# A change to a kernel

A Trainium2 kernel in Tile. Each change is traced through the code before it is run; then its result is given, and at the end why.

## The inputs

From the reference program:

~~~python
D_MODEL = 1024
BATCH = 1
SEQ = 512
DEPTH = 2
N_MIXERS = 2
N_S5_LAYERS = (DEPTH + 1) // 2
N_ATTN_LAYERS = DEPTH // 2
S5_GROUP = 16
S5_GROUPS = D_MODEL // S5_GROUP
S5_STATE = 64
S5_DT_MIN = 1e-3
S5_DT_MAX = 1e-1
S5_EIG_CLIP = -1e-4
ATTN_HEAD_DIM = 64
ATTN_HEADS = D_MODEL // (2 * ATTN_HEAD_DIM)
Q_BLOCK = 128
REL_BUCKETS = 32
REL_MAX_DIST = 128
D_FF = 2816
CONV_WIDTH = 3
NORM_EPS = 1e-6
SUBLN_EPS = 1e-5
kernel_name = "hybrid_s5_diffattn_convffn_encoder"
_drawn_inputs = setup_inputs
def setup_inputs(seed: int = 0) -> dict:
    key = jax.random.key(seed)
    ks = jax.random.split(key, 32)
    nA, nB = N_S5_LAYERS, N_ATTN_LAYERS
    G, P, C = S5_GROUPS, S5_STATE, S5_GROUP
    D, F, dh = D_MODEL, D_FF, ATTN_HEAD_DIM
    nrm = jax.random.normal
    f32 = jnp.float32
    lam_im_base = jnp.pi * jnp.arange(P, dtype=f32)
    return {
        "x": nrm(ks[0], (BATCH, SEQ, D), f32),
        "rel_bias": 0.5 * nrm(ks[1], (REL_BUCKETS, ATTN_HEADS), f32),
        "norm_mix_g": 1.0 + 0.02 * nrm(ks[2], (DEPTH, D), f32),
        "norm_ffn_g": 1.0 + 0.02 * nrm(ks[3], (DEPTH, D), f32),
        "final_norm_g": 1.0 + 0.02 * nrm(ks[4], (D,), f32),
        "s5_lambda_re": -0.5 + 0.01 * nrm(ks[5], (nA, 2, G, P), f32),
        "s5_lambda_im": lam_im_base + 0.01 * nrm(ks[6], (nA, 2, G, P), f32),
        "s5_log_step": jax.random.uniform(ks[7], (nA, 2, G), f32,
                                          minval=math.log(S5_DT_MIN), maxval=math.log(S5_DT_MAX)),
        "s5_b_re": nrm(ks[8], (nA, 2, G, P, C), f32) * (0.5 / C) ** 0.5,
        "s5_b_im": nrm(ks[9], (nA, 2, G, P, C), f32) * (0.5 / C) ** 0.5,
        "s5_c_re": nrm(ks[10], (nA, 2, G, C, P), f32) * (0.5 / P) ** 0.5,
        "s5_c_im": nrm(ks[11], (nA, 2, G, C, P), f32) * (0.5 / P) ** 0.5,
        "s5_d": nrm(ks[12], (nA, D), f32),
        "s5_glu_w": nrm(ks[13], (nA, D, D), f32) * D ** -0.5,
        "s5_glu_b": 0.01 * nrm(ks[14], (nA, D), f32),
        "attn_w_qkv": nrm(ks[15], (nB, D, 3 * D), f32) * D ** -0.5,
        "attn_lambda_q1": 0.1 * nrm(ks[16], (nB, dh), f32),
        "attn_lambda_k1": 0.1 * nrm(ks[17], (nB, dh), f32),
        "attn_lambda_q2": 0.1 * nrm(ks[18], (nB, dh), f32),
        "attn_lambda_k2": 0.1 * nrm(ks[19], (nB, dh), f32),
        "attn_subln_g": 1.0 + 0.02 * nrm(ks[20], (nB, 2 * dh), f32),
        "attn_w_o": nrm(ks[21], (nB, D, D), f32) * D ** -0.5,
        "ffn_w_up": nrm(ks[22], (DEPTH, D, 2 * F), f32) * D ** -0.5,
        "ffn_conv_w": nrm(ks[23], (DEPTH, CONV_WIDTH, 2 * F), f32) * CONV_WIDTH ** -0.5,
        "ffn_conv_b": 0.01 * nrm(ks[24], (DEPTH, 2 * F), f32),
        "ffn_w_down": nrm(ks[25], (DEPTH, F, D), f32) * F ** -0.5,
    }
def setup_inputs(seed=0):
    import zlib
    import numpy as np
    out = dict(_drawn_inputs(seed))
    spreads = {}
    factors = {'norm_ffn_g': 2.976,
     'final_norm_g': 24.284,
     's5_lambda_re': 200.0,
     's5_glu_b': 8.0,
     'attn_subln_g': 84.306,
     'ffn_conv_b': 4.931,
     's5_lambda_im': 24.32,
     's5_log_step': 25.515,
     's5_b_re': 33.728,
     's5_b_im': 33.56,
     's5_c_re': 33.704,
     's5_c_im': 33.4}
    for name, (base, spread) in spreads.items():
        noise = np.random.default_rng([zlib.crc32(name.encode()), seed]).standard_normal(out[name].shape)
        drawn = base * np.exp(spread * noise) if base else spread * noise
        out[name] = __import__('jax').numpy.asarray(drawn.astype(out[name].dtype))
    for name, factor in factors.items():
        out[name] = (out[name] * factor).astype(out[name].dtype)
    return out
~~~

## The kernel

This version passes the check below. Parts that the changes do not touch are left out, as marked.

~~~python
import math
from contextlib import ExitStack
import numpy as np
import concourse.bass as bass
import concourse.tile as tile
from concourse import mybir
from concourse._compat import with_exitstack
F32 = mybir.dt.float32
F32R = mybir.dt.float32r
I32 = mybir.dt.int32
AF = mybir.ActivationFunctionType
ALU = mybir.AluOpType
# ... lines 13 to 28 left out
NVEC = 393
@with_exitstack
def trunk(ctx, tc, xs, xt, sp, bx, cx, sv, vec, lamv, biasw, wglu, wup, wdn, wv, wqk, wo, out):
    nc = tc.nc
    V, S, G, PE, SY = nc.vector, nc.scalar, nc.gpsimd, nc.tensor, nc.sync
    def pool(name, bufs, side=None, space=None):
        kw = dict(name=name, bufs=bufs, reuse_waits="tile")
        if side:
            kw["side"] = side
        if space:
            kw["space"] = space
        return tc.alloc_tile_pool(**kw)
    ctx.enter_context(tc.manual_schedule())
    const = pool("const", 1, "left")
    hup = pool("hup", 1, "left")
    ap_ = pool("arena", 4, "left")
    def arena(dt, shape, name):
        return ap_.tile(shape, dt, tag="A", name=name)
    u = hup.tile([128, 64, 64], F32, tag="hu", name="u")
    s5c = pool("s5c", 1, "left")
# ... lines 49 to 52 left out
    vect = const.tile([128, NVEC], F32, name="vect")
    izp = pool("iz", 1, "left")
    IZ = izp.tile([128, 64, 2, 2, 32], F32, name="IZ")
    syp = pool("syp", 4, "left")
    cpool = pool("cpool", 1, "right")
# ... lines 58 to 60 left out
    vs = pool("vs", 1, "right")
    sq = arena(F32, [128, 4096], "sq")
    tsc = arena(F32, [128, 4096], "tsc")
    bxt = arena(F32, [128, 2, 2048], "bxt")
# ... lines 65 to 71 left out
    SY.dma_start(out=vect, in_=vec)
# ... lines 73 to 79 left out
    S.activation(warm, ones, AF.Sin)
    units = [(wglu[i], 2048) for i in range(4)]
    def ffn_units(l):
        us = [(wup[l, j], 2048) for j in range(12)]
        us += [(wdn[l, m], 1408) for m in range(8)]
        us += [(wup[l, j], 2048) for j in range(12, 22)]
        us += [(wdn[l, 8 + m], 1408) for m in range(8)]
        return us
    units += ffn_units(0)
    units += [(wv[i], 1024) for i in range(8)]
# ... lines 90 to 95 stand in the diff
        def dma(self):
            i = self.nd
            if i < len(units):
                src, n = units[i]
                r = self.rawp.tile([128, 2048], F32, tag="raw", name=f"raw{i}")
# ... lines 101 to 130 stand in the diff
        for _ in range(iters):
            V.tensor_tensor(tmp, dst, dst, op=ALU.mult)
            if V is G:
                V.tensor_tensor(tmp, tmp, src, op=ALU.mult)
                V.tensor_scalar(tmp, tmp, -0.5, 1.5, op0=ALU.mult, op1=ALU.add)
                V.tensor_tensor(dst, dst, tmp, op=ALU.mult)
                continue
            V.scalar_tensor_tensor(tmp, tmp, -0.5, src, op0=ALU.mult, op1=ALU.mult)
            V.scalar_tensor_tensor(dst, tmp, 1.5, dst, op0=ALU.add, op1=ALU.mult)
    def chains(*gens):
        live = list(gens)
        while live:
            for g in list(live):
                try:
                    next(g)
# ... lines 146 to 157 left out
    def squares(i0, i1):
        for i in range(i0, i1):
            S.activation(sq[:, 1024 * i:1024 * i + 1024], uf[:, 1024 * i:1024 * i + 1024], AF.Square)
        for i in range(2 * i0, 2 * i1):
            PE.matmul(ssp, lhsT=bd, rhs=sq[:, 512 * i:512 * i + 512], start=(i == 0), stop=(i == 7))
    squares(0, 2)
    def gain(g0, g1):
        for gi in range(g0, g1):
            S.activation(u[:, gi], u[:, gi], AF.Copy, scale=gnu[:, gi:gi + 1])
    def ugain(c):
        ug = u[:, 8 * c:8 * c + 8]
        G.tensor_tensor(ug, ug, gnu[:, 8 * c:8 * c + 8].unsqueeze(2).to_broadcast([128, 8, 64]), op=ALU.mult)
    NGA = 40
    lre, lim, lst = spt[:, 0], spt[:, 1], spt[:, 2]
    def vexp(dst, z):
# ... lines 173 to 175 left out
        V.tensor_scalar(n, z, LOG2E, MAGIC, op0=ALU.mult, op1=ALU.add)
        yield
        V.tensor_scalar(n, n, MAGIC, None, op0=ALU.subtract)
# ... lines 179 to 183 left out
        V.tensor_scalar(p, r, EXP_C[7], None, op0=ALU.mult)
# ... lines 185 to 188 left out
        V.tensor_scalar(r.bitcast(I32), n, 127.0, 8388608.0, op0=ALU.add, op1=ALU.mult)
        yield
        V.scalar_tensor_tensor(dst, p, 1.0, r, op0=ALU.add, op1=ALU.mult)
        yield
    step, mag, ang, nn, rr, sh, cs, sn, zz = (tmp() for _ in range(9))
    nr, den, q1, q2, q3, q4 = (tmp() for _ in range(6))
# ... lines 195 to 197 left out
        V.tensor_tensor(q1, lre, lre, op=ALU.mult)
        yield
        V.tensor_tensor(q2, lim, lim, op=ALU.mult)
        yield
        V.tensor_tensor(den, q1, q2, op=ALU.add)
# ... lines 203 to 205 left out
    def ch_ang():
        V.tensor_tensor(ang, step, lim, op=ALU.mult)
# ... lines 208 to 210 left out
        V.tensor_scalar(nn, nn, MAGIC, None, op0=ALU.subtract)
# ... lines 212 to 219 left out
        S.activation(sh, rr, AF.Sin, scale=0.5)
# ... lines 221 to 225 left out
        V.tensor_tensor(cs, sh, sh, op=ALU.mult)
        yield
        V.tensor_scalar(cs, cs, -2.0, 1.0, op0=ALU.mult, op1=ALU.add)
        yield
    def ch_mag():
        V.tensor_tensor(zz, step, lre, op=ALU.mult)
# ... lines 232 to 241 left out
    V.tensor_tensor(PRh[:, 1], mag, cs, op=ALU.mult)
# ... lines 243 to 245 left out
    def cmul(orr, oi, ar, ai, br, bi, n, alt=0, V=V):
        v = [m[:, 0:64 * n] for m in (gbuf if V is G else mbuf[4 * alt:4 * alt + 4])]
        if n > 1:
            v = [m.rearrange("p (k d) -> p k d", d=64) for m in v]
        V.tensor_tensor(v[0], ar, br, op=ALU.mult)
        yield
        V.tensor_tensor(v[1], ai, bi, op=ALU.mult)
        yield
        V.tensor_tensor(v[2], ar, bi, op=ALU.mult)
        yield
        V.tensor_tensor(v[3], ai, br, op=ALU.mult)
        yield
        V.tensor_tensor(orr, v[0], v[1], op=ALU.subtract)
        yield
        V.tensor_tensor(oi, v[2], v[3], op=ALU.add)
# ... lines 261 to 270 left out
        V.tensor_tensor(q1, nr, lre, op=ALU.mult)
# ... lines 272 to 274 left out
        V.tensor_tensor(q2, nr, lim, op=ALU.mult)
        yield
        V.tensor_tensor(q1, q1, q3, op=ALU.add)
        yield
        V.tensor_tensor(q4, q4, q2, op=ALU.subtract)
# ... lines 280 to 297 left out
        for _ in range(3):
# ... lines 299 to 308 left out
    def ftab(g4):
        f = F[g4] = ps1.tile([128, 2, 2, 8, 16], F32, tag="F", name="F", bufs=2)
        for dr in range(2):
            for ti, tab in enumerate((FRh, FIh)):
                src = tab[64 * dr:64 * dr + 64, :, g4 * 16:g4 * 16 + 16]
                if dr == 0:
                    src = src[:, ::-1]
                for ri in range(2):
                    dst = f[64 * ri:64 * ri + 64, dr, ti]
# ... lines 318 to 325 left out
        G.tensor_tensor(ub, ub, rst.unsqueeze(1).to_broadcast([128, 8, 64]), op=ALU.mult)
# ... lines 327 to 346 left out
    W = []
    def wbuild():
        for c in range(16):
            b4, hf, dr = c // 4, c // 2 % 2, c % 2
# ... lines 351 to 353 left out
            dst = W[b4][:, dr, hf * 8:hf * 8 + 8]
# ... lines 355 to 364 left out
            else:
                for i in range(2):
                    wa = ps2.tile([128, 4, 8, 16], F32, tag="yp", name="wa", bufs=6)
                    part = slice(4 * i, 4 * i + 4)
# ... lines 369 to 424 left out
    def vmul2(b, vb):
# ... lines 426 to 433 left out
        else:
            kfix(6)
            for q in range(2):
                part = slice(4 * q, 4 * q + 4)
                V.tensor_tensor(vb2[:, part], bc(Yb, dr * 64 + p2 * 8)[:, part], tab[:, part], op=ALU.mult)
                V.tensor_tensor(vb[:, part], vb[:, part], vb2[:, part], op=ALU.add)
    def kfix(p2):
        kq, kp = kqs[p2], kpst.pop(p2)
# ... lines 442 to 446 left out
    acc = [s5c.tile([128, 2, 32], F32, name=f"acc{i}") for i in range(2)]
# ... lines 448 to 468 left out
    for b in range(16):
# ... lines 470 to 475 left out
        for q in range(2):
            if b < 16:
                last = b == 15 and q == 1
# ... lines 479 to 487 left out
        if b == 15:
# ... lines 489 to 492 left out
            in_mm(15, vtt.pop(15))
        if b < 16:
# ... lines 495 to 497 left out
            for q in range(2):
                for i in range(4):
                    dg = d0 + q * 4 + i
                    PE.matmul(
# ... lines 502 to 514 left out
            for _ in range(4):
                next(fgen, None)
            for _ in range((0, 4, 4, 2, 2, 2, 0, 0, 2, 2, 2, 2, 2, 2)[b] if b < 14 else 0):
                next(tgen, None)
        if dr == 1 and p2 > 0:
            kt(p2 - 1, kqs.pop(p2 - 1))
        for _ in range(WOPS.get(b, 0)):
            next(wgen)
    def toeplitz():
        kfix(7)
        kt(7, kqs.pop(7))
        vs.release()
        ps1.release()
        tp = pool("tp", 1, "left")
# ... lines 529 to 533 left out
        return tp, TT, pool("ps2", 1, space=PSUM), pool("w2p", 1, "right")
    yb = {}
    def intra(bk):
        yp = ps2.tile([128, 4, 8, 16], F32, tag="yp", name="yp", bufs=6)
        yb[bk] = yp
        for pl in range(4):
            for e in range(2):
                gi = (bk * 4 + pl) * 2 + e
                PE.matmul(yp[64 * e:64 * e + 64, pl], lhsT=u[:, gi], rhs=TT[:, :, gi], start=(pl == 0), stop=False,
                          skip_group_check=True)
# ... lines 544 to 546 left out
    def out_half(bk, half, dr):
        yp = yb[bk]
        j0 = 32 * half
        for pl in range(4):
            pr = bk * 4 + pl
            for e in range(2):
                gl = (pr % 8) * 2 + e
                r0 = 64 * e + j0
                PE.matmul(yp[r0:r0 + 32, pl], lhsT=IZ[:, j0:j0 + 32, dr, e, pr], rhs=W[pr // 8][:, dr, gl],
                          start=False, stop=True, skip_group_check=True, tile_position=(0, r0))
    S.activation(warm, ones, AF.Gelu_apprx_tanh)
    LS = 4
    def states(St, b8, dr, lo, hi, eng):
        for e in range(2):
            for ri in range(2):
                src = St[64 * e:64 * e + 64, lo:hi, dr, ri]
                if dr == 0:
                    dst = IZ[64 * ri:64 * ri + 64, b8 + lo:b8 + hi, dr, e]
                else:
                    dst = IZ[64 * ri:64 * ri + 64, 64 - b8 - hi:64 - b8 - lo, dr, e]
                    src = src[:, ::-1]
                (V.tensor_copy if eng is V else S.copy)(dst, src)
    def wchunk():
        for _ in range(3):
            next(wgen)
    plan = {}
    for at_s, kind, bk in EV:
        f = {"w": wchunk, "i": lambda bk=bk: intra(bk), "y": lambda bk=bk: S.copy(ys[:, bk], yb.pop(bk)), "f": lambda bk=bk: out_half(bk, 0, 0),
             "b": lambda bk=bk: out_half(bk, 1, 1)}[kind]
        plan.setdefault(at_s, []).append(f)
    for s in range(64):
# ... lines 578 to 584 left out
        cur = St[:, sl]
        if s < 63:
# ... lines 587 to 592 left out
            def prod(dr, st):
                V.tensor_tensor(prd[dr], st[:, dr].unsqueeze(1).to_broadcast([128, 2, 2, 32]), cft[dr], op=ALU.mult)
            def plus(dr, s):
                V.tensor_tensor(acc[dr], prd[dr][:, 0], IZ[:, s if dr == 0 else 63 - s, dr], op=ALU.add)
            def upd(dr):
                V.tensor_tensor(nx[:, dr], prd[dr][:, 1, ::-1], acc[dr], op=ALU.add)
            if s == 0:
                for f in (lambda: prod(0, cur), lambda: prod(1, cur), lambda: plus(0, 0), lambda: upd(0),
                          lambda: prod(0, nx), lambda: plus(0, 1), lambda: plus(1, 0), lambda: upd(1)):
# ... lines 602 to 604 left out
            for dr in dirs:
                prod(dr, cur)
            for dr in dirs:
                plus(dr, s)
            for dr in range(2):
                upd(dr)
        if s == 59:
            for dr in range(2):
                states(St, 56, dr, 0, LS, S)
        if sl == 7:
            for dr in range(2):
                states(St, s - 7, dr, LS if s == 63 else 0, 8, V if s == 63 and dr == 1 else S)
            St = Sn
    tp.release()
# ... lines 619 to 625 stand in the diff
    def ghl(m):
        i = (m % 4) * 2 + m // 4
        t = gx[i // 4]
        return t[:, i % 4, 0], t[:, i % 4, 1]
    Yt = {}
    def out_fin(bk):
        if bk in ASIDE:
            yb[bk] = psc.tile([128, 4, 8, 16], F32, tag="st"[bk], name="yf", bufs=1)
        yp = yb[bk]
        for pl in range(4):
            pr = bk * 4 + pl
            for dr in range(2):
                for e in range(2):
                    j0 = 32 * (1 - dr)
                    r0 = 64 * e + j0
                    PE.matmul(yp[r0:r0 + 32, pl], lhsT=IZ[:, j0:j0 + 32, dr, e, pr],
                              rhs=W[pr // 8][:, dr, (pr % 8) * 2 + e], start=bk in ASIDE and pl == 0, stop=True,
                              skip_group_check=True, tile_position=(0, r0))
        if bk % 2 == 0:
            Yt[bk // 2] = syp.tile([128, 8, 8, 16], F32, tag="yy", name="Y")
        y = yb.pop(bk)
# ... lines 647 to 651 left out
    def chan(blk):
        Y = Yt.pop(blk)
        if gx[blk // 2] is None:
            gx[blk // 2] = arena(F32R, [128, 4, 2, 512], f"gx{blk}")
        g = gx[blk // 2][:, 2 * (blk % 2):2 * (blk % 2) + 2].rearrange("p e i (j t) -> p i e j t", t=8)
        for hf in range(2):
            tr = ps2.tile([128, 2, 64, 4], F32, tag="yp", name="tr", bufs=6)
            for t in range(4):
                PE.transpose(tr[:, :, :, t].rearrange("p e j -> p (e j)"),
                             Y[:, 4 * hf + t].rearrange("p r c -> p (r c)"), ident)
            for e in range(2):
                ghi, glo = (g[:, i, e, :, 4 * hf:4 * hf + 4] for i in range(2))
                (S.copy if hf == 0 else V.tensor_copy)(ghi, tr[:, e])
                V.tensor_tensor(glo, tr[:, e], ghi.bitcast(F32), op=ALU.subtract)
    ws.split(0, eng=G)
    ws.split(1, eng=G)
# ... lines 668 to 671 left out
        if i > 0:
            chan(border[i - 1])
    chan(border[3])
    h = hup.tile([128, 8, 512], F32, tag="hu", name="h")
    for i in range(2):
        SY.dma_start(out=h[:, 4 * i:4 * i + 4], in_=xt[:, 2048 * i:2048 * i + 2048].rearrange("p (m t) -> p m t", t=512))
    ps2.release()
    psc.release()
    syp.release()
    izp.release()
# ... lines 682 to 688 stand in the diff
        PE.matmul(ps, lhsT=wh, rhs=xh, start=first, stop=False)
        PE.matmul(ps, lhsT=wh, rhs=xl, start=False, stop=False)
        PE.matmul(ps, lhsT=wl, rhs=xh, start=False, stop=last)
    ssum = [None]
    pend = []
    def settle():
        for f in pend:
            f()
        pend.clear()
    def norm_part(m, gcol, first, split=True):
        settle()
        if split:
            gc = vect[:, gcol + m:gcol + m + 1]
            S.activation(xhi[:, m], h[:, m], AF.Copy, scale=gc)
            pend.append(lambda: V.scalar_tensor_tensor(
                xlo[:, m], h[:, m], gc, xhi[:, m].bitcast(F32), op0=ALU.mult, op1=ALU.subtract))
        sqt = wk.tile([128, 512], F32, tag="sqt", name="sqt", bufs=2)
        S.activation(sqt, h[:, m], AF.Square)
        if first:
            ssum[0] = wk.tile([128, 512], F32, tag="ssum", name="ssum", bufs=1)
            G.tensor_copy(ssum[0], sqt)
        else:
            G.tensor_tensor(ssum[0], ssum[0], sqt, op=ALU.add)
    def rstd_stat(src, n, eps, V=V):
        st = psd[0].tile([128, 512], F32, tag="aux", name="st", bufs=1)
        for q in range(4):
            PE.matmul(st[:, q:q + 1], lhsT=src[:, 128 * q:128 * q + 128], rhs=ones, start=True, stop=True)
        t3 = wk.tile([128, 3, 4], F32, tag="t3", name="t3", bufs=2)
        if V is G:
            S.activation(t3[:, 0], st[:, 0:4], AF.Copy, bias=eps, scale=1.0 / n)
# ... lines 719 to 722 left out
    def rstd_bcast(rt, n):
        rp = psd[0].tile([128, 512], F32, tag="aux", name="rp", bufs=1)
        for q in range(4):
            PE.matmul(rp[:, 128 * q:128 * q + 128], lhsT=rt[:, q:q + 1].to_broadcast([128, 128]), rhs=ident,
# ... lines 727 to 730 left out
    psd[0] = pool("ps3", 1, space=PSUM)
    gl = pool("glu", 1, "left")
    lamt = gl.tile([128, 4, 64], F32, name="lamt")
    S.dma_start(out=lamt, in_=lamv)
# ... lines 735 to 741 left out
    V.tensor_tensor(nlam, lsum[:, 3:4], lsum[:, 2:3], op=ALU.subtract)
    V.tensor_scalar(nlam, nlam, -LAMBDA_INIT, None, op0=ALU.add)
    gsub = const.tile([128, 1], F32, name="gsub")
    V.tensor_scalar(gsub, vect[:, C_SUB:C_SUB + 1], 1.0 - LAMBDA_INIT, None, op0=ALU.mult)
    hb = gl.tile([128, 8], F32, name="hb")
    V.tensor_scalar(hb, vect[:, C_GLUB:C_GLUB + 8], 0.5, None, op0=ALU.mult)
    korder = [k for b in border for k in (b, b + 4)]
    gsum = []
    def gate_sum(m):
        gsum.append(gl.tile([128, 512], F32, tag="gs", name="gs", bufs=2))
        G.tensor_tensor(gsum[-1], *(x.bitcast(F32) for x in ghl(m)), op=ALU.add)
    gate_sum(0)
    for un in range(4):
        wh, wl = ws.start()
        if un == 0:
            ws.split(0, "h")
        for ml in range(2):
            m = 2 * un + ml
            gs = gsum.pop()
            if m < 7:
                gate_sum(m + 1)
            ps = psd[0].tile([128, 512], F32, tag="mm", name="ps", bufs=6)
            for ki, k in enumerate(korder):
                ghi, glo = ghl(k)
                o = (ml * 8 + k) * 128
                mm3(ps, wh[:, o:o + 128], wl[:, o:o + 128], ghi, glo, ki == 0, ki == 7)
            th = gl.tile([128, 512], F32, tag="th", name="th", bufs=2)
            S.activation(th, ps, AF.Tanh, bias=hb[:, m:m + 1], scale=0.5)
            ws.split(ml, "l")
            V.scalar_tensor_tensor(th, th, 1.0, gs, op0=ALU.add, op1=ALU.mult)
            V.scalar_tensor_tensor(h[:, m], th, 0.5, h[:, m], op0=ALU.mult, op1=ALU.add)
            if m < 7:
                ws.split(1 - ml, "h")
            norm_part(m, C_FFN0, m == 0)
# ... lines 776 to 797 stand in the diff
        def conv(j, gv, tb, cw, acc):
            V.scalar_tensor_tensor(acc, tb[:, 0:512], cw[0], acc, op0=ALU.mult, op1=ALU.add)
            V.scalar_tensor_tensor(acc, tb[:, 2:514], cw[2], acc, op0=ALU.mult, op1=ALU.add)
            if gv == 0:
                S.activation(acc, acc, AF.Silu)
# ... lines 803 to 815 stand in the diff
            for f in todo:
                f()
        def upmm(w, gv, k, ps):
            o = (gv * 8 + k) * 128
            mm3(ps, w[0][:, o:o + 128], w[1][:, o:o + 128], xhi[:, k], xlo[:, k], k == 0, k == 7)
        def up(j):
            w = ws.start()
            if j == 0:
                ws.split(0)
                pss = [psd[0].tile([128, 512], F32, tag="mm", name="ps", bufs=6) for _ in range(2)]
                for k in range(10):
                    for gv in range(2):
                        o = (gv * 8 + k) * 128
                        if k < 8:
                            PE.matmul(pss[gv], lhsT=w[0][:, o:o + 128], rhs=xhi[:, k], start=k == 0, stop=False)
                            PE.matmul(pss[gv], lhsT=w[0][:, o:o + 128], rhs=xlo[:, k], start=False, stop=False)
                    for gv in range(2):
                        o = (gv * 8 + k - 2) * 128
                        if k > 1:
                            PE.matmul(pss[gv], lhsT=w[1][:, o:o + 128], rhs=xhi[:, k - 2], start=False, stop=k == 9)
                ws.split(1)
                state["first"] = pss, rstd_stat(ssum[0], D, 1e-6)
                return
            for gv in range(2):
                ws.split(gv, "h")
                ps = psd[0].tile([128, 512], F32, tag="mm", name="ps", bufs=6)
                for k in range(8):
                    upmm(w, gv, k, ps)
                    if j == 1 and gv == 0 and k == 5:
                        ws.split(0, "l")
                        pss, rt = state["first"]
                        state["rb"] = rstd_bcast(rt, D)
                        evac(0, 0, pss[0])
                        evac(0, 1, pss[1])
# ... lines 850 to 873 stand in the diff
            sq = {}
            gc = [vect[:, next_gcol + m:next_gcol + m + 1] for m in range(8)]
            def stat(c, src, first, last):
                for q in range(2 * c, 2 * c + 2):
                    PE.matmul(st[:, q:q + 1], lhsT=src(q), rhs=ones, start=first and q == 0, stop=last,
                              skip_group_check=True)
            def newton(c):
                stat(c, lambda q: sq[c][:, 128 * (q % 2):128 * (q % 2) + 128], False, True)
                t3 = sq["t", c] = wk.tile([128, 3, 4], F32, tag="t3", name="t3", bufs=2)[:, :, 0:2]
                V.tensor_scalar(t3[:, 0], st[:, 2 * c:2 * c + 2], 1.0 / D, 1e-6, op0=ALU.mult, op1=ALU.add)
                rsqrt(t3[:, 1], t3[:, 0], t3[:, 2])
            def scale(c):
                cs = slice(256 * c, 256 * c + 256)
                rp = psd[0].tile([128, 512], F32, tag="mm", name="rp", bufs=6)[:, 0:256]
                for q in range(2):
                    PE.matmul(rp[:, 128 * q:128 * q + 128], lhsT=sq["t", c][:, 1, q:q + 1].to_broadcast([128, 128]),
# ... lines 890 to 893 left out
                for m in (0, 1, 5, 2, 3, 6, 4, 7) if c == 0 else range(8):
                    if m == 7:
                        V.scalar_tensor_tensor(hg[:, m, cs], h[:, m, cs], gc[m], rp, op0=ALU.mult, op1=ALU.mult)
                    elif c == 0 and m in (5, 6):
                        G.tensor_tensor(hg[:, m, cs], hg[:, m, cs], rb, op=ALU.mult)
                    else:
                        V.tensor_tensor(hg[:, m, cs], hg[:, m, cs], rp, op=ALU.mult)
                for i, (a, b) in enumerate(((0, 2), (2, 4), (4, 6), (6, 7), (7, 8)) if c else ((0, 2), (2, 4), (4, 6), (6, 8))):
                    (S if c and i % 2 else SY).dma_start(out=outv[:, a:b, cs], in_=hg[:, a:b, cs])
            for c in range(2):
                cs = slice(256 * c, 256 * c + 256)
                for m in (6, 7):
                    if c == 0:
                        w[m] = ws.start()
                        if m == 6:
                            ws.split(0)
# ... lines 910 to 927 stand in the diff
                        G.tensor_tensor(ssum[0][:, cs], ssum[0][:, cs], sq[c], op=ALU.add)
                        S.activation(hg[:, m, cs], h[:, m, cs], AF.Copy, scale=gc[m])
            newton(1)
            scale(1)
        for j in range(12):
            up(j)
# ... lines 934 to 939 stand in the diff
        settle()
        fp.release()
    ffn(0, C_MIX1)
    psd[0].release()
    at = pool("attn", 1, "left")
    psd[0] = pool("ps4", 1, space=PSUM)
    def bank(tag, name):
        return psd[0].tile([128, 512], F32, tag=tag, name=name, bufs={"sc": 3, "tr": 1, "pj": 2, "pv": 1, "aux": 1}[tag])
    vsl = [arena(F32R, [128, 4, 2, 512], f"v{i}") for i in range(2)]
    for eh in range(2):
        vps = [bank(t, "vps") for t in (("sc", "sc", "sc", "tr"), ("pj", "pj", "pv", "sc"))[eh]]
        for un in range(4):
            wh, wl = ws.start()
            ws.split(0)
            ws.split(1)
            for kl in range(2):
                k = un * 2 + kl
                for q in range(4):
                    xh, xl = xhi[:, k, 128 * q:128 * q + 128], xlo[:, k, 128 * q:128 * q + 128]
                    wk_h, wk_l = wh[:, kl * 512:kl * 512 + 512], wl[:, kl * 512:kl * 512 + 512]
                    PE.matmul(vps[q], lhsT=xh, rhs=wk_h, start=(k == 0), stop=False)
                    PE.matmul(vps[q], lhsT=xh, rhs=wk_l, start=False, stop=False)
                    PE.matmul(vps[q], lhsT=xl, rhs=wk_h, start=False, stop=(k == 7))
# ... lines 963 to 968 left out
        for q in range(4):
            hi, lo = vsl[eh][:, q, 0], vsl[eh][:, q, 1]
            S.activation(hi, vps[q], AF.Copy, scale=rtk[:, q:q + 1])
            V.scalar_tensor_tensor(lo, vps[q], rtk[:, q:q + 1], hi.bitcast(F32), op0=ALU.mult, op1=ALU.subtract)
# ... lines 973 to 985 left out
    def proj(hd, which):
        st = {}
        def evac(ps):
# ... lines 989 to 993 left out
            rows = (slice(0, 64), slice(64, 128))
            for c in range(2):
                S.activation(t[rows[c], 2 * which + c], tq[rows[c]], AF.Copy)
            def low():
                for c in range(2):
                    V.tensor_tensor(t[rows[1 - c], c] if which == 0 else t[rows[c], 4], tq[rows[c]],
                                    t[rows[c], 2 * which + c].bitcast(F32), op=ALU.subtract)
            lows.append(low)
# ... lines 1002 to 1004 left out
        def part(k0):
            def f():
                if k0 == 0:
                    st["w"] = ws.start()
                    st["ps"] = bank("pj", "pj")
                if k0 % 4 == 0:
                    ws.split(k0 // 4, eng=G)
                wh, wl = st["w"]
                for k in range(k0, k0 + 2):
                    mm3(st["ps"], wh[:, k * 128:k * 128 + 128], wl[:, k * 128:k * 128 + 128], xhi[:, k], xlo[:, k],
                        k == 0, k == 7)
                if k0 == 6:
                    post.append(lambda: evac(st["ps"]))
            return f
        return [part(k0) for k0 in (0, 2, 4, 6)]
    ot = {}
    wop = {}
    def owt(hf, m):
        un = 2 * hf + m // 4
        if un not in wop:
            wop[un] = ws.start()
        return wop[un]
    def osum(hf, m, ps, ks):
        wh, wl = owt(hf, m)
        for k in ks:
            o = ((m % 4) * 4 + k) * 128
            mm3(ps, wh[:, o:o + 128], wl[:, o:o + 128], ot[hf][:, k, 0], ot[hf][:, k, 1], k == 0, k == 3)
    def oadd(hf, m, ps, first=False):
        V.tensor_tensor(h[:, m], ps, h[:, m], op=ALU.add)
        if hf == 1:
            norm_part(m, C_FFN1, first)
    def ofull(hf, m):
        def f():
            ps = bank("pj", "po")
            osum(hf, m, ps, range(4))
            oadd(hf, m, ps)
            if m % 2 == 0:
                ws.split(m % 4 // 2, eng=G)
# ... lines 1043 to 1047 left out
    def scores(i):
# ... lines 1049 to 1051 left out
        pss = [bank("sc", "sc") for _ in range(2)]
        for c in range(2):
            PE.matmul(pss[c], lhsT=t[:, c, 128 * q:128 * q + 128], rhs=t[:, 2 + c], start=True, stop=False)
        for c in range(2):
            r = slice(64 * c, 64 * c + 64)
            PE.matmul(pss[c], lhsT=t[r, c, 128 * q:128 * q + 128], rhs=t[r, 4], start=False, stop=True)
        sc[i] = []
        for c in range(2):
            s = at.tile([128, 512], F32, tag=f"s{c}", name="s", bufs=3 - c)
            V.tensor_tensor_reduce(s, pss[c], biases[hd][:, 384 - 128 * q:896 - 128 * q], op0=ALU.add, op1=ALU.max,
                                   scale=1.0, scalar=-3.0e38, accum_out=mx[:, c:c + 1])
            sc[i].append(s)
# ... lines 1064 to 1072 left out
        S.activation(sc[i][1], sc[i][1], AF.Copy, scale=mx[:, 7:8])
    def norm2(i):
        s0, s1 = sc.pop(i)
        V.scalar_tensor_tensor(s0, s0, mxs.pop(i)[:, 6:7], s1, op0=ALU.mult, op1=ALU.add)
        pds[i] = s0
    ptt = arena(F32R, [128, 4, 2, 512], "pt")
    def transp(i):
        pd = pds.pop(i)
        q = i % 4
        ps = bank("tr", "ptp").rearrange("p (k t) -> p k t", t=128)
        for kt in range(4):
            PE.transpose(ps[:, kt], pd[:, 128 * kt:128 * kt + 128], ident)
        hi, lo = ptt[:, :, 0, 128 * q:128 * q + 128], ptt[:, :, 1, 128 * q:128 * q + 128]
        S.activation(hi, ps, AF.Copy)
        return lambda: V.tensor_tensor(lo, ps, hi.bitcast(F32), op=ALU.subtract)
    pvs = {}
    def pv(hd):
        ps = bank("pv", "pvp")
        for kt in range(4):
            c0 = 128 * (hd % 4)
            vh, vl = (vsl[hd // 4][:, kt, i, c0:c0 + 128] for i in range(2))
            mm3(ps, vh, vl, ptt[:, kt, 0], ptt[:, kt, 1], kt == 0, kt == 3)
# ... lines 1095 to 1099 left out
    def sub2(hd):
        ps, _, rt = pvs.pop(hd)
        rb = rstd_bcast(rt, 128)
        pvs[hd] = (ps, rb)
    def sub3(hd):
        ps, rb = pvs.pop(hd)
        tq = wk.tile([128, 512], F32, tag="sqt", name="tq", bufs=2)
        V.scalar_tensor_tensor(tq, ps, gsub, rb, op0=ALU.mult, op1=ALU.mult)
        if hd % 4 == 0:
            ot[hd // 4] = arena(F32R, [128, 4, 2, 512], f"o{hd}")
        o = ot[hd // 4]
        S.activation(o[:, hd % 4, 0], tq, AF.Copy)
        post.insert(0, lambda: V.tensor_tensor(o[:, hd % 4, 1], tq, o[:, hd % 4, 0].bitcast(F32), op=ALU.subtract))
# ... lines 1113 to 1124 left out
    def fl(n=1):
        for _ in range(n):
            if fill:
                fill.pop()()
    fl(6)
    for i in range(32):
# ... lines 1131 to 1140 left out
        lo = transp(i - 2) if i >= 2 and not late else None
# ... lines 1142 to 1144 left out
        if lo:
            lo()
# ... lines 1147 to 1161 left out
    def part(m, tag, ks=range(3)):
        if m not in pp:
            pp[m] = bank(tag, "po")
# ... lines 1165 to 1171 left out
    part(0, "sc", (0, 1))
    part(1, "sc", (0, 1))
    transp(31)()
    ws.split(0)
    ws.split(1)
    part(0, "sc", (2,))
    part(1, "sc", (2,))
    pv(7)
    part(2, "sc")
    sub1(7, V)
    part(3, "tr")
    part(4, "pj", (0,))
    sub2(7)
    part(4, "pj", (1, 2))
    part(5, "pj")
    sub3(7)
    flush()
    for n, m in enumerate(range(8)):
        if m not in pp:
            part(m, ("pj", "pv", "sc")[m - 5])
        osum(1, m, pp[m], [3])
        oadd(1, m, pp[m], n == 0)
        if m == 3:
            ws.split(0, "h")
            ws.split(1, "h")
            ws.split(0, "l")
        elif m == 4:
            ws.split(1, "l")
    settle()
# ... lines 1201 to 1212 stand in the diff
    ws.rawp.release()
    ap_.release()
    hup.release()
    const.release()
def _buckets():
    rel = np.arange(-511, 512)
    n = np.abs(rel)
    nf = np.maximum(n, 1).astype(np.float32)
    large = 8 + (np.log(nf / np.float32(8)) / np.float32(math.log(128 / 8)) * np.float32(8)).astype(np.int32)
    large = np.minimum(large, 15)
# ... lines 1223 to 1300 left out
~~~

## The check

Each version is built for the chip and then run in the instruction-level simulator with its race detector on. The run must end, and the outputs must be finite and agree with the reference within bounds. A version can fail by a data race, a semaphore race, a deadlock, NaN or inf, wrong values, a read of memory that it has not written, or a refusal by the build. The simulator fills memory that was never written with NaN and refuses most reads of bytes that still belong to an earlier tile. Tile gives a tile its slot at its first write; tiles of one tag take their slots in the order in which the code first writes them, while other ready work may be reordered; a deadlock over slots is found when the kernel is built. The race detector takes semaphore waits and drains, with what follows from them, as order. Queue order serves between TensorE's matmuls and transposes, except in the row-tile case below; on another engine it does not order a compute instruction's write after an earlier compute instruction's read, whatever the distance. It also counts as data races, when nothing orders them, two engines on one PSUM bank and 32-partition quadrant, reads included; two matmuls from different row tiles of one tiling mode into one bank and quadrant; and two Pool instructions in which different Q7 cores both read or both write the same 16 partitions, the cores being counted from each operand's start partition. A wait on an engine's compute instruction covers its earlier compute instructions. Most reads of SBUF or PSUM bytes last written under another tensor's name are refused, padding included.

## Change 1, to the kernel above

~~~diff
--- before.py
+++ after.py
@@ -90,6 +90,60 @@
     units += [(wqk[h // 2, h % 2], 1024) for h in range(16)]
     units += [(wo[i], 2048) for i in range(4)]
     units += ffn_units(1)
+    f1 = 4 + 38 + 8 + 16 + 4
+    pair_at = {4 + o + m for o in (12, 30) for m in (0, 2, 4, 6)} | {f1 + 12 + m for m in (0, 2, 4, 6)}
+    pair_at |= {f1 + 30 + m for m in (0, 2, 4)}
+    class Cols:
+        def __init__(self):
+            self.parts = []
+        def __getitem__(self, key):
+            c = key[1]
+            t, c0 = next((t, c0) for t, c0, c1 in self.parts if c0 <= c.start < c1)
+            return t[:, c.start - c0:c.stop - c0]
+    class Pair:
+        def __init__(self, ws, i):
+            self.ws, self.i = ws, i
+            self.hl = {}
+        def view(self, r, odd=None):
+            raw = self.ws.raw[self.i + r]
+            if odd is None:
+                return raw[:, 1408:2048].rearrange("p (k c) -> p k c", c=128)
+            return raw[:, 0:1280].rearrange("p (k two c) -> p two k c", two=2, c=128)[:, odd]
+        def src(self, n):
+            if n in (0, 1, 4):
+                return self.view(0, 0 if n == 0 else 1)
+            if n in (2, 3):
+                return self.view(1)
+            if n == 5:
+                return self.view(1, 1)
+            return self.x
+        def total(self, n):
+            w = self.view
+            if n == 2:
+                V.tensor_tensor(w(1), w(1, 0), w(1, 1), op=ALU.add)
+            elif n == 3:
+                V.tensor_tensor(w(1), w(1), w(0, 0), op=ALU.subtract)
+            elif n == 4:
+                V.tensor_tensor(w(0, 1), w(0, 1), w(1), op=ALU.subtract)
+            else:
+                self.x = self.ws.xtile()[:, 0:640].rearrange("p (k c) -> p k c", c=128)
+                V.tensor_tensor(self.x, w(0, 0), w(1, 0), op=ALU.subtract)
+        def left(self, n):
+            return self.ws.raw[self.i + n - 4][:, 1280:1408]
+        def h(self, n):
+            hi, lo = self.hl[n] = self.ws.tiles()
+            S.activation(hi[:, 0:640].rearrange("p (k c) -> p k c", c=128), self.src(n), AF.Copy)
+            if n in (4, 5):
+                S.activation(hi[:, 640:768], self.left(n), AF.Copy)
+        def l(self, n):
+            hi, lo = self.hl[n]
+            V.tensor_tensor(lo[:, 0:640].rearrange("p (k c) -> p k c", c=128), self.src(n),
+                            hi[:, 0:640].bitcast(F32).rearrange("p (k c) -> p k c", c=128), op=ALU.subtract)
+            if n in (4, 5):
+                V.tensor_tensor(lo[:, 640:768], self.left(n), hi[:, 640:768].bitcast(F32), op=ALU.subtract)
+        def done(self, r):
+            del self.ws.raw[self.i + r]
+            self.ws.dma()
     class WStream:
         def __init__(self):
             self.raw, self.hl, self.nd, self.ns, self.cur = {}, {}, 0, 0, -1
@@ -101,30 +155,41 @@
                 SY.dma_start(out=r[:, 0:n], in_=src)
                 self.raw[i] = r
                 self.nd += 1
+        def tiles(self):
+            return [self.whl.tile([128, 1024], F32R, tag=t, name=t) for t in ("hi", "lo")]
         def split(self, half, parts="hl", eng=V):
             i = self.ns
             if i >= len(units):
                 return
             n = units[i][1]
+            pair = i in pair_at
             if half == 0 and "h" in parts:
-                self.hl[i] = (
-                    self.whl.tile([128, 2048], F32R, tag="hi", name=f"hi{i}"),
-                    self.whl.tile([128, 2048], F32R, tag="lo", name=f"lo{i}"),
-                )
+                self.hl[i] = Pair(self, i) if pair else (Cols(), Cols())
+            if pair:
+                for c in parts:
+                    (self.hl[i].h if c == "h" else self.hl[i].l)(half)
+                if half == 1 and "l" in parts:
+                    self.ns += 2
+                return
             h0, h1 = (0, n // 256 * 128) if half == 0 else (n // 256 * 128, n)
             hi, lo = self.hl[i]
             if "h" in parts:
+                if half == 0 or n > 1024:
+                    for c, t in zip((hi, lo), self.tiles()):
+                        c.parts.append((t, h0, h1 if n > 1024 else n))
                 S.activation(hi[:, h0:h1], self.raw[i][:, h0:h1], AF.Copy)
             if "l" in parts:
                 eng.tensor_tensor(lo[:, h0:h1], self.raw[i][:, h0:h1], hi[:, h0:h1].bitcast(F32), op=ALU.subtract)
                 if half == 1:
                     del self.raw[i]
                     self.ns += 1
+                    self.dma()
         def start(self):
             self.cur += 1
-            while self.nd < min(self.cur + 3, len(units)):
-                self.dma()
-            return self.hl.pop(self.cur)
+            w = self.hl.pop(self.cur)
+            if isinstance(w, Pair):
+                self.cur += 1
+            return w
     ws = WStream()
     def rsqrt(dst, src, tmp, iters=3, V=V):
         V.tensor_scalar(dst.bitcast(I32), src.bitcast(I32), -0.5, 1597463007.0, op0=ALU.mult, op1=ALU.add)
@@ -619,7 +684,7 @@
     w2p.release()
     cpool.release()
     ws.rawp = pool("raw", 2, "right")
-    ws.whl = pool("whl", 2, "right")
+    ws.whl = pool("whl", 4, "right")
     ws.dma()
     ws.dma()
     gx = [None, None]
@@ -682,7 +747,7 @@
     s5c.release()
     xnp = pool("xnp", 1, "left")
     wk = pool("wk", 1, "left")
-    xhi = xnp.tile([128, 8, 512], F32R, name="xhi")
+    xhi = xnp.tile([128, 8, 512], F32R, tag="xh", name="xhi")
     xlo = xnp.tile([128, 8, 512], F32R, name="xlo")
     psd = [None]
     def mm3(ps, wh, wl, xh, xl, first, last):
@@ -776,22 +841,25 @@
     gl.release()
     settle()
     def ffn(l, next_gcol):
+        hg = None
         fp = pool(f"ffn{l}", 1, "left")
-        tpb = [fp.tile([128, 514], F32, name=f"tpb{i}") for i in range(4)]
+        tpb = [fp.tile([128, 514], F32, name=f"tpb{i}") for i in range(3)]
         for t in tpb:
             G.memset(t[:, 0:514:513], 0.0)
         _, rb = None, None
         acts = {}
+        fifth = [None]
+        ws.xtile = lambda: fp.tile([128, 1024], F32, tag="x", name="x", bufs=1)
         state = {"rb": None, "slot": None, "nt": 0}
         later = []
         def evac(j, gv, ps):
-            tb = tpb[state["nt"] % 4]
+            tb = tpb[state["nt"] % 3]
             state["nt"] += 1
             c = gv * NF + j
             cw = [vect[:, C_CW + (l * 3 + i) * 44 + c:C_CW + (l * 3 + i) * 44 + c + 1] for i in range(3)]
             cb = vect[:, C_CB + l * 44 + c:C_CB + l * 44 + c + 1]
             V.tensor_tensor(tb[:, 1:513], ps, state["rb"], op=ALU.mult)
-            acc = fp.tile([128, 512], F32, tag="acc", name="acc", bufs=4)
+            acc = fp.tile([128, 512], F32, tag="acc", name="acc", bufs=3)
             S.activation(acc, tb[:, 1:513], AF.Identity, bias=cb, scale=cw[1])
             flush()
             later.append(lambda: conv(j, gv, tb, cw, acc))
@@ -803,13 +871,53 @@
                 state["gate"] = acc
                 return
             a0 = state["gate"]
-            if j % 4 == 0:
-                state["slot"] = arena(F32R, [128, 4, 2, 512], f"act{l}_{j}")
-            hi, lo = (state["slot"][:, j % 4, i] for i in range(2))
-            V.tensor_tensor(a0, a0, acc, op=ALU.mult)
-            S.activation(hi, a0, AF.Copy)
-            later.append(lambda: V.tensor_tensor(lo, a0, hi.bitcast(F32), op=ALU.subtract))
-            acts[j] = (hi, lo)
+            hf, jl = j // 11, j % 11
+            if jl == 10:
+                hi, lo = acts[hf, "left"] = [acts[hf, i].rest for i in range(2)]
+                V.tensor_tensor(a0, a0, acc, op=ALU.mult)
+                S.activation(hi, a0, AF.Copy)
+                later.append(lambda: V.tensor_tensor(lo, a0, hi.bitcast(F32), op=ALU.subtract))
+                return
+            kp = jl // 2
+            if jl % 2 == 0:
+                state["pa"] = fp.tile([128, 2, 512], F32, tag="pa", name="pa", bufs=1)
+                state["pair"] = Acts(hf, kp)
+            pa, ab = state["pa"], state["pair"]
+            V.tensor_tensor(pa[:, jl % 2], a0, acc, op=ALU.mult)
+            wait = hf == 1 and kp == 0
+            if jl % 2 == 0 and not wait or jl % 2 == 1 and wait:
+                later.append(lambda: ab.first(pa))
+            if jl % 2 == 1:
+                later.append(lambda: ab.second(pa))
+        class Acts:
+            def __init__(self, hf, kp):
+                self.hf, self.kp = hf, kp
+            def first(self, pa):
+                if self.kp < 4:
+                    t = arena(F32R, [128, 4096], f"act{l}_{self.hf}_{self.kp}")
+                    self.rest = t[:, 3584:4096]
+                else:
+                    t = fp.tile([128, 3584], F32R, tag="fifth", name="fifth", bufs=1)
+                self.hl = t[:, 0:3584].rearrange("p (i n c) -> p i n c", i=2, c=256)
+                acts[self.hf, self.kp] = self
+                self.put(0, 1, pa[:, 0:1, 0:256])
+            def put(self, n0, n1, src):
+                S.activation(self.hl[:, 0, n0:n1], src, AF.Copy)
+                V.tensor_tensor(self.hl[:, 1, n0:n1], src, self.hl[:, 0, n0:n1].bitcast(F32), op=ALU.subtract)
+            def second(self, pa):
+                x = ws.xtile().rearrange("p (n c) -> p n c", c=256)
+                b = pa.rearrange("p j (n c) -> p j n c", c=256)
+                S.activation(self.hl[:, 0, 1:3], b[:, 1], AF.Copy)
+                V.tensor_tensor(x[:, 0], b[:, 0, 1], b[:, 0, 0], op=ALU.subtract)
+                V.tensor_tensor(x[:, 1], b[:, 1, 1], b[:, 0, 1], op=ALU.subtract)
+                V.tensor_tensor(x[:, 2], x[:, 1], b[:, 0, 0], op=ALU.add)
+                V.tensor_tensor(x[:, 3], b[:, 1, 0], x[:, 2], op=ALU.subtract)
+                S.activation(self.hl[:, 0, 3:7], x, AF.Copy)
+                V.tensor_tensor(self.hl[:, 1, 1:3], b[:, 1], self.hl[:, 0, 1:3].bitcast(F32), op=ALU.subtract)
+                later.append(lambda: V.tensor_tensor(self.hl[:, 1, 3:7], x, self.hl[:, 0, 3:7].bitcast(F32),
+                                                     op=ALU.subtract))
+            def op(self, n):
+                return self.hl[:, 0, n], self.hl[:, 1, n]
         def flush():
             todo = later[:]
             later.clear()
@@ -850,24 +958,91 @@
                 evac(j, gv, ps)
                 if j > 1 or gv == 1:
                     ws.split(gv, "l")
+        def mm2(ps, wh, wl, ah, al, first):
+            for i, (w, x) in enumerate(((wh, ah), (wh, al), (wl, ah))):
+                PE.matmul(ps, lhsT=w, rhs=x, start=first and i == 0, stop=True, skip_group_check=True)
         def down(hf):
             flush()
-            for m in range(8 if hf == 0 or l == 0 else 6):
-                wh, wl = ws.start()
-                if m == 0:
+            npair = 4 if hf == 0 or l == 0 else 3
+            half = (slice(0, 256), slice(256, 512))
+            prev = None
+            for mp in range(npair):
+                m = 2 * mp
+                w = ws.start()
+                if mp == 0:
+                    w.total(2)
+                    w.h(2)
+                nw = [None]
+                bank = {}
+                def prod(n, op, name, part=0, first=False):
+                    if name not in bank:
+                        bank[name] = psd[0].tile([128, 512], F32, tag="mm", name="ps", bufs=6)
+                    hi, lo = w.hl[n]
+                    for kp in range(5):
+                        mm2(bank[name][:, half[part]], hi[:, 128 * kp:128 * kp + 128], lo[:, 128 * kp:128 * kp + 128],
+                            *acts[hf, kp].op(op), first and kp == 0)
+                def left(n, name):
+                    hi, lo = w.hl[n]
+                    ah, al = acts[hf, "left"]
+                    for part in range(2):
+                        mm2(bank[name][:, half[part]], hi[:, 640:768], lo[:, 640:768], ah[:, half[part]], al[:, half[part]],
+                            False)
+                def add(dst, src):
+                    V.tensor_tensor(dst, src, dst, op=ALU.add)
+                def twice(x):
+                    return x.unsqueeze(1).to_broadcast([128, 2, 256])
+                def norm(r):
+                    if hf == 1 and l == 0:
+                        norm_part(r, next_gcol, r == 0)
+                    elif hf == 1:
+                        norm_part(r, next_gcol, r == 0, False)
+                        S.activation(hg[:, r], h[:, r], AF.Copy, scale=vect[:, next_gcol + r:next_gcol + r + 1])
+                prod(0, 0, "b1", 0, True)
+                if prev:
+                    prev()
+                if mp == 0:
                     flush()
-                ws.split(0)
-                ws.split(1)
-                ps = psd[0].tile([128, 512], F32, tag="mm", name="ps", bufs=6)
-                for k in range(11):
-                    ah, al = acts[hf * 11 + k]
-                    mm3(ps, wh[:, k * 128:k * 128 + 128], wl[:, k * 128:k * 128 + 128], ah, al, k == 0, k == 10)
-                V.tensor_tensor(h[:, m], ps, h[:, m], op=ALU.add)
-                if hf == 1 and l == 0:
-                    norm_part(m, next_gcol, m == 0)
-                elif hf == 1:
-                    norm_part(m, next_gcol, m == 0, False)
-                    S.activation(hg[:, m], h[:, m], AF.Copy, scale=vect[:, next_gcol + m:next_gcol + m + 1])
+                w.l(2)
+                w.total(3)
+                w.h(3)
+                prod(1, 1, "b2", 0, True)
+                add(h[:, m, half[0]], bank["b1"][:, half[0]])
+                w.total(4)
+                w.h(4)
+                w.l(3)
+                prod(2, 3, "b5", 0, True)
+                w.h(5)
+                w.l(4)
+                w.total(6)
+                w.done(0)
+                prod(3, 5, "b1")
+                add(h[:, m:m + 2, half[1]], twice(bank["b5"][:, half[0]]))
+                w.h(6)
+                w.l(5)
+                w.done(1)
+                prod(4, 2, "b2", 1)
+                left(4, "b2")
+                add(h[:, m, half[1]], bank["b1"][:, half[0]])
+                w.l(6)
+                ws.split(0, "h")
+                prod(5, 6, "b4", 0, True)
+                left(5, "b4")
+                add(h[:, m], bank["b2"])
+                norm(m)
+                ws.split(0, "l")
+                ws.split(1, "h")
+                prod(6, 4, "b1")
+                add(h[:, m + 1], bank["b4"])
+                ws.split(1, "l")
+                if mp < npair - 1:
+                    nw = ws.hl[ws.cur + 1]
+                    nw.total(2)
+                    nw.h(2)
+                def last(m=m, b1=bank["b1"], norm=norm):
+                    add(h[:, m + 1].rearrange("p (n c) -> p n c", c=256), twice(b1[:, half[0]]))
+                    norm(m + 1)
+                prev = last
+            prev()
         def finish():
             w = {}
             st = psd[0].tile([128, 512], F32, tag="aux", name="st", bufs=1)
@@ -910,18 +1085,27 @@
                             ws.split(1)
                             settle()
                     wh, wl = w[m]
-                    ps = psd[0].tile([128, 512], F32, tag="mm", name="ps", bufs=6)[:, 0:256]
-                    for k in range(11):
-                        ah, al = acts[11 + k]
-                        mm3(ps, wh[:, k * 128:k * 128 + 128], wl[:, k * 128:k * 128 + 128], ah[:, cs], al[:, cs],
-                            k == 0, k == 10)
+                    ps = psd[0].tile([128, 512], F32, tag="mm", name="ps", bufs=6)
+                    p1 = psd[0].tile([128, 512], F32, tag="mm", name="p1", bufs=6) if c == 0 else ps
+                    for n, k in enumerate((0, 2, 4, 6, 8, 1, 3, 5, 7, 9, 10)):
+                        if k == 10:
+                            ah, al = (x[:, cs] for x in acts[1, "left"])
+                        else:
+                            ah, al = acts[1, k // 2].op((2 * c + c if k % 2 == 0 else 1 + c))
+                        mm2((p1 if k % 2 == 0 and k < 10 else ps)[:, 0:256], wh[:, k * 128:k * 128 + 128],
+                            wl[:, k * 128:k * 128 + 128], ah, al, n == 0 or c == 0 and n == 5)
+                        k = n
+                        if c == 0 and n == 5:
+                            for i in range(2):
+                                x = h[:, m, 256 * i:256 * i + 256]
+                                V.tensor_tensor(x, p1[:, 0:256], x, op=ALU.add)
                         if m == 7 and k == 8:
                             stat(c, lambda q: ssum[0][:, 128 * q:128 * q + 128], True, False)
                         if c == 1 and m == 6 and k == 4:
                             newton(0)
                         if c == 1 and m == 7 and k == 4:
                             scale(0)
-                    V.tensor_tensor(h[:, m, cs], ps, h[:, m, cs], op=ALU.add)
+                    V.tensor_tensor(h[:, m, cs], ps[:, 0:256], h[:, m, cs], op=ALU.add)
                     sq[c] = wk.tile([128, 512], F32, tag="sqt", name="sqt", bufs=2)[:, 0:256]
                     S.activation(sq[c], h[:, m, cs], AF.Square)
                     if m == 6:
@@ -934,6 +1118,8 @@
         down(0)
         for j in range(12, 22):
             up(j)
+        if l == 1:
+            hg = xnp.tile([128, 8, 512], F32, tag="xh", name="hg")
         down(1)
         if l == 1:
             finish()
@@ -1201,12 +1387,9 @@
     at.release()
     psd[0].release()
     psd[0] = pool("ps5", 1, space=PSUM)
-    fin = pool("fin", 1, "left")
-    hg = fin.tile([128, 8, 512], F32, name="hg")
     outv = out.rearrange("p (m t) -> p m t", t=512)
     ffn(1, C_FIN)
     psd[0].release()
-    fin.release()
     wk.release()
     xnp.release()
     ws.whl.release()
~~~

### Trace

1. Hunks in order.
 - `pair_at`, `Cols`, `Pair`: two 1408-column down units are used together, with sums placed in raw columns 1408:2048, in place in the raw tile, and in an `x` tile.
 - `WStream`: `hi`/`lo` tiles become 1024 wide, DMA moves from `start` to `split`/`done`, and `whl` goes from bufs 2 to 4.
 - `xhi` gets tag `xh`, and `hg` moves to that tag.
 - `ffn`: tpb 4 to 3, acc 4 to 3, new tags `pa`, `x`, `fifth`.
 - `conv`/`Acts`: seven 256-column operands per pair of k.
 - `down`: seven products in banks b1, b2, b5, b4.
 - `finish`: new operands and `p1`. Pool `fin` is gone.

2. Are the pair indices right? `ffn_units` has 12+8+10+8 = 38 entries, with down units at offsets 12 and 30. Layer 0 pairs start at 16, 18, 20, 22 and 34..40. f1 = 70, so layer 1 pairs start at 82..88 and 100, 102, 104. Units 106 and 107 stay ordinary for `finish`. `start` adds one more to `cur` for a Pair, so `ws.hl[ws.cur + 1]` is the next pair's entry.

3. Algebra. Name W00=w(0,0), W01=w(0,1), W10, W11, and B11=pa[0] first half, B12, B21=pa[1] first half, B22.
 - Weights: total(2) is S1=W10+W11; total(3) is S2=S1-W00; total(4) is W01-S2; total(6) is W00-W10.
 - Operands: 0 B11, 1 B21, 2 B22, 3 B12-B11, 4 B22-B12, 5 B22-B12+B11, 6 B21-operand 5.
 - h[m] first half gets W00·B11 + W01·B21.
 - h[m] second half gets P(S1,3) + P0 + P(S2,5) + P(S4,2).
 - h[m+1] first half gets P0+P(S2,5)+P(S3,4)+P(W11,6).
 - h[m+1] second half gets P0+P(S2,5)+P(S3,4)+P(S1,3).
 
 These are Winograd's identities, and operand 6 carries the sign that makes its term an addition. `left` adds k=10 in both halves.

4. PSUM bits. b2: `prod(1,1,"b2",0,True)` clears the bank, then `prod(4,2,"b2",1)` with start False finds clear bits in columns 256:512 and overwrites, and `left` accumulates. b4: product 5 starts the first half, and `left` overwrites then holds the second. b1 is started once and accumulated after VectorE reads, which the PSUM page of the Trainium skill allows when synchronised. Tile orders those accesses. Nothing reads b1 or b5 beyond `half[0]`.

5. Does some raw tile go too early? `nd = ns + 2` holds: each ordinary split ends with one `dma()`, while a pair advances ns by 2 and calls `done` twice. At `done(0)` the last reads of raw i are h(4), l(4), their `left` columns, and total(6), all written before it. `done(1)` follows l(5), and src(6) is `self.x`. The next `split(0,"h")` comes after both. total(4) overwrites w(0,1) after l(1); total(3) overwrites S1 after l(2). Scratch 1408:2048 is written by total(2) under the same tile before any read, and that instruction reads DMA'd bytes of raw i+1, so it follows the slot's DMA.

6. `hi`/`lo` slots, four deep. h(4) needs tile 0: product 0 is issued. h(5) needs 1, h(6) needs 2 (product 2 is issued), the next h(0) needs 3, the next h(1) needs 4 after `left(4)`, nw.h(2) needs 5 after `left(5)`, and the next h(3) needs 6. Entry from up(11): h(0) needs half a of unit 10's tile, h(2) and h(3) need unit 11's, already used. In `finish`, unit 107 needs tiles 5 and 6, used. For 2048 units, the halves need the unit before last. For 1024 units one tile serves both halves, and V's 512-wide slices stay inside it. The 1408 units split as 640 and 768, and k·128 never straddles 640.

7. Acts. At up(11), j=11 has hf=1 and jl=0, before `down(0)`. `wait` defers `first` to jl=1, so no arena tile of half 1 is wanted before `down(0)`. kp 0..3 take four arena slots, and kp 4 takes `fifth`. Three trips: j=0 queues `first`; j=9's `second` runs in evac(10,1), its low part in evac(11,0), before down's flush; for j=20 `second` runs in evac(21,1) and its low part in down's first flush. j=21's low is queued by that flush and written by the `mp == 0` flush, before `left`. `x` has one slot: each deferred read is issued before the next `xtile`.

8. Does `acc` with three slots close a cycle? For j=10, tiles A (gate), B, then C at evac(11,0). Flush there runs conv(10,1), which ends B's use and queues `lo` reading a0=A. At evac(11,1) tile D is written by S before the flush that issues that `lo`. If D had to take A's slot, S would wait on a later instruction. B is however finished one flush earlier, and Tile takes slots from a free pool, so D waits for B only. For other j, `a0` is finished within conv. The remaining case j=21 is followed by no evac. The suspicion closes on the free pool, with some risk.

9. PSUM tag `mm`, six banks: b1, b2, b5, b4, b1', b2'. b5' needs the old b1, whose `prev()` is issued after prod(0) of the new pair. In `finish` c=0 uses two banks per m; all have readers issued.

10. `finish`. c=0: even k use op 0 into p1, odd k op 1 into ps, starts at n=0 and n=5. p1 is added to both halves of h. c=1: even k use op 3 = B12-B11, so the earlier addition of W·B11 supplies the rest; odd k use op 2. k=10 uses the `left` columns. `k = n` keeps the probes at 4 and 8.

11. `hg`: its first write is in down(1) of layer 1, after up(21), the last xhi reader. `norm_part(..., False)` does not touch xhi. The closure sees the assignment made before `down(1)`. In layer 0 hg stays None and is unused.

12. Space. fp: tpb 6168 + acc 6144 + pa 4096 + x 4096 + fifth 14336 = 34840 bytes. Others: hup 16384, arena 65536, xnp 32768, raw 16384, whl 32768 = 163840. Subtotal 198680. wk: sqt 4096, ssum 2048, t3 96, perhaps a 2048 broadcast tile, 8288. vect 1572, with ident and small tiles near 600. About 209140 against about 208 KiB. Left-out tiles could add some, so the total is close but fits on what is printed. Before, layer 1 held 32800 for fin plus ffn; growth there is 2040 bytes.

13. Operand legality: V reads one PSUM input per instruction, with a zero-step broadcast in `twice`. GpSimd gets no PSUM operand. Matmul moving operands are F32R 256 wide. `pa`'s first write by V waits for S's reads of the old tile, and later V writes follow it.

14. Forecast: no certain fault. The riskiest new accesses are acc's fourth live tile at evac(11,1), closed by B's last read in conv(10,1), and the space total. The arithmetic is exact Winograd with hi/lo splits, so rounding grows little. A pass is expected.

Verdict before the run: it passes the check (chance of passing: 82 in 100).

### Result

The version passed the check. It also gave the right result on a Trainium2 chip.

## Why change 1 passed

A near version deadlocked:

~~~text
DeadlockException: Deadlock detected!
Tile raw18_3630 (needed by I-3631, InstDMACopy from kernel.py::155) is waiting for a slot of tag 'raw' of pool 'raw' (bufs=2); all of that tag's slots are held by raw16_3396, raw17_3476.
Tile act0_1_0_3575 (needed by I-3576, InstActivation from kernel.py::903) is waiting for a slot of tag 'A' of pool 'arena' (bufs=4); all of that tag's slots are held by act0_0_0_2761, act0_0_1_2918, act0_0_2_3075, act0_0_3_3232.
If the tiles on a line above must be live at the same time, raise bufs= for their tag or give some of them another tag.
  line 1475, in kernel: with tile.TileContext(nc) as tc:
~~~

From that version to this one (the hunks that bear on the fault; 7 others are left out):

~~~diff
--- before.py
+++ after.py
@@ -884,7 +885,8 @@
             pa, ab = state["pa"], state["pair"]
             V.tensor_tensor(pa[:, jl % 2], a0, acc, op=ALU.mult)
-            if jl % 2 == 0:
+            wait = hf == 1 and kp == 0
+            if jl % 2 == 0 and not wait or jl % 2 == 1 and wait:
                 later.append(lambda: ab.first(pa))
-            else:
+            if jl % 2 == 1:
                 later.append(lambda: ab.second(pa))
         class Acts:
~~~

The easiest place to break is the half boundary. Unit j=11 has `hf, jl = j // 11, j % 11` equal to 1, 0 and is evacuated before `down(0)`. Its `conv(11,1)` runs in `down(0)`'s opening `flush()` and may queue work for the `flush()` under `if mp == 0`.

The near version queued `ab.first(pa)` whenever `jl % 2 == 0`. That second flush then issued a ScalarE activation into act0_1_0. The message shows the tile waiting for arena tag 'A', whose four slots are held by act0_0_0 to act0_0_3. `down(0)` reads those through its last pair, so none is free. The activation stands on ScalarE ahead of `w.h(3)` and `w.h(4)`. Products and the last reads of raw16 depend on these, and `done(0)` requests raw18 afterwards. That explains the message's second line, with raw16 and raw17 holding both raw slots. The chain through ScalarE is likely; the message names only the waiting tiles and holders.

Here `wait = hf == 1 and kp == 0` moves `first` to jl=1, j=12, after `down(0)` is written. Until then j=11's product stays in `pa`. The fifth block of half 0 has its own tag, so four arena slots suffice. The deciding rule, slots given at first write and checked at build, comes from the check's text and the message.

The trace in hindsight. Step 7 decided it: it names `wait` and the arena tile of half 1. Its words "before `down(0)`" are loose: the near version asked for the tile inside `down(0)`, and it must not be wanted until `down(0)` has made its last reads.

Step 5 is false at "`nd = ns + 2` holds": a pair's `split(1, "l")` adds 2 to `ns` with no DMA, so `nd` equals `ns` until `done(0)`. It is `ns + 2` again only after `done(1)`. The step's conclusion stands, since the next split follows both.

Step 9 is false at "b5' needs the old b1" under step 8's free pool: the readers of old b2, b5 and b4 are also already issued, so any of them can serve.

Step 8 rested on a guess about slot choice, and step 12 partly on left-out tiles. The pass settles that the build found no slot cycle and enough space.

To carry over. When deferred work crosses a phase boundary, find the flush that really runs it and check that its first write needs no slot held by tiles the coming phase still reads.
